# A change to a kernel

A Trainium2 kernel in Tile. Each change is traced through the code before it is run; then its result is given, and at the end why.

## The inputs

From the reference program:

~~~python
D_MODEL = 1024
BATCH = 1
SEQ = 256
DEPTH = 2
GRID_W = 64
CTX_LEN = 256
QBLOCK = 128
ROPE_BASE = 10000.0
EPS = 1e-6
RNN_WIDTH = D_MODEL
RNN_BLOCKS = 8
RNN_BLOCK_W = RNN_WIDTH // RNN_BLOCKS
CONV_W = 4
LRU_C = 8.0
MLA_HEADS = 16
MLA_Q_RANK = 3 * D_MODEL // 8
MLA_KV_RANK = D_MODEL // 4
MLA_NOPE = 64
MLA_ROPE = 32
MLA_V = 64
MLA_SCALE = (MLA_NOPE + MLA_ROPE) ** -0.5
DIFF_HEADS = 8
DIFF_HD = 64
DIFF_V = 2 * DIFF_HD
DIFF_SCALE = DIFF_HD ** -0.5
FFN_HIDDEN = -(-8 * D_MODEL // (3 * 256)) * 256
N_BRANCH = 3
IN_SPLITS = (RNN_WIDTH, RNN_WIDTH, MLA_Q_RANK, MLA_KV_RANK, MLA_ROPE,
             DIFF_HEADS * 2 * DIFF_HD, DIFF_HEADS * 2 * DIFF_HD, DIFF_HEADS * DIFF_V,
             N_BRANCH * D_MODEL)
IN_COLS = sum(IN_SPLITS)
kernel_name = "hybrid_rglru_mla_diffattn_dit_prefix"
~~~

The reference program's inputs, by name, type and shape:

~~~text
x: float32 [1, 256, 1024]
c: float32 [1, 1024]
ctx: float32 [1, 256, 1024]
c_ctx: float32 [1024]
w_mod: float32 [2, 1024, 6144]
b_mod: float32 [2, 6144]
norm1_g: float32 [2, 1024]
norm2_g: float32 [2, 1024]
w_in: float32 [2, 1024, 8864]
conv_w: float32 [2, 4, 1024]
conv_b: float32 [2, 1024]
lru_wa: float32 [2, 2, 8, 128, 128]
lru_ba: float32 [2, 2, 1024]
lru_wi: float32 [2, 2, 8, 128, 128]
lru_bi: float32 [2, 2, 1024]
lru_lambda: float32 [2, 2, 1024]
mla_qn_g: float32 [2, 384]
mla_w_uq: float32 [2, 384, 1536]
mla_kvn_g: float32 [2, 256]
mla_w_ukv: float32 [2, 256, 2048]
mla_q_g: float32 [2, 96]
mla_k_g: float32 [2, 96]
diff_q_g: float32 [2, 64]
diff_k_g: float32 [2, 64]
diff_lambda: float32 [2, 4, 64]
diff_subln_g: float32 [2, 128]
w_br_a: float32 [2, 1024, 1024]
w_br_b: float32 [2, 1024, 1024]
w_br_c: float32 [2, 1024, 1024]
w_out: float32 [2, 1024, 1024]
w_ffn_in: float32 [2, 1024, 5632]
w_ffn_out: float32 [2, 2816, 1024]
~~~

## The kernel

This version passes the check below. Parts that the changes do not touch are left out, as marked.

~~~python
import math
from collections import deque
from contextlib import ExitStack
import concourse.bass as bass
import concourse.tile as tile
from concourse import mybir
from concourse.masks import make_identity
from concourse._compat import with_exitstack
F32 = mybir.dt.float32
F32R = mybir.dt.float32r
I32 = mybir.dt.int32
AF = mybir.ActivationFunctionType
ALU = mybir.AluOpType
AX = mybir.AxisListType
PSUM = bass.MemoryType.PSUM
P = 128
D = 1024
KT = 8
SEQ = 256
CTX = 256
T = SEQ + CTX
LAYERS = 2
HID = 2816
FT = HID // P
GRID_W = 64
EPS = 1e-6
N1, N2, CW, CB, BA, BI, LA, QN, KVN, SUB, GQ, GK, BM = 0, 8, 16, 48, 56, 72, 88, 104, 107, 109, 110, 111, 112
NPRM = 160
RQ, RK, RDQ, RDK = 0, 32, 64, 128
NROW = 192
W_RX, W_RG, W_MG, W_DQ, W_DK, W_DV, W_BA, W_BB, W_BC, W_OUT, W_G, W_U = 0, 4, 8, 20, 24, 28, 32, 36, 40, 44, 48, 59
NPAIR = 70
MODT = [(0, s) for s in range(2, 6)] + [(1, s) for s in range(6)]
MODX = 3
WB = 3
PRE = (9000, 4500)
MLA_STEP = (2000, 2000)
DIFF_ROW = (3000, 2500)
DIFF_STEP = (3000, 4000)
RX_SHARE = (0.55, 0.65)
RG_SHARE = (1.0, 0.8)
PACE = (0.6, 1.6, 1.8)
WEIGHTS_FIRST = 90
NORMS_FIRST = 300
PAIR_FIRST = 2000
@with_exitstack
def tile_hybrid(ctx: ExitStack, tc: tile.TileContext, xt, cvec, cwide, prm, row, dlam, rope, wmod, wmod0, wmodt, wfm, wcq, wckv, wuq, wukv, wlru, wfo, out):
    nc = tc.nc
    V = nc.vector
    A = nc.scalar
    G = nc.gpsimd
    const = ctx.enter_context(tc.tile_pool(name="const", bufs=1))
    lay = ctx.enter_context(tc.tile_pool(name="lay", bufs=1))
    sm = ctx.enter_context(tc.tile_pool(name="sm", bufs=4))
    big = ctx.enter_context(tc.tile_pool(name="big", bufs=5))
    wp = ctx.enter_context(tc.tile_pool(name="wp", bufs=WB))
    dram = ctx.enter_context(tc.tile_pool(name="dram", bufs=1, space=bass.MemoryType.DRAM))
    nc.scalar.preload_act_table_set("natural_log_exp_and_others")
    cv = const.tile([P, KT, 2], F32, name="cv")
    nc.sync.dma_start(cv, cvec)
    x = big.tile([P, KT, T], F32, tag="big", name="x0")
# ... lines 62 to 64 left out
    for l in range(LAYERS):
        pt_ = const.tile([P, NPRM], F32, name=f"prm{l}")
        nc.sync.dma_start(pt_, prm[l])
        prmt.append(pt_)
        modt.append(const.tile([P, 6, 2, KT], F32, name=f"mod{l}"))
    pp = ctx.enter_context(tc.tile_pool(name="pp", bufs=1, space=PSUM, reuse_waits="tile"))
    def ps_mm(name):
        return pp.tile([P, 512], F32, tag="mm", name=name, bufs=3)
    def ps_tr(name):
        return pp.tile([P, 512], F32, tag="tr", name=name, bufs=2)
    spare, banks = [None], [None]
    def three_banks(stage):
        if spare[0] is not None:
            spare[0].close()
        spare[0] = ctx.enter_context(ExitStack())
        banks[0] = spare[0].enter_context(tc.tile_pool(name=stage, bufs=1, space=PSUM, reuse_waits="tile"))
    three_banks("sc")
    singles = [3]
    def ps_sc(name):
        return banks[0].tile([P, 512], F32, tag="sc", name=name, bufs=singles[0])
    turn = [0]
    five = [0]
    def ps_five(name):
        five[0] += 1
        return (ps_mm, ps_tr, ps_mm, ps_tr, ps_mm)[(five[0] - 1) % 5](name)
    def ps_any(name):
        turn[0] += 1
        return (ps_mm, ps_mm, ps_tr, ps_tr, ps_sc, ps_sc, ps_mm, ps_sc)[(turn[0] - 1) % 8](name)
    ident = const.tile([P, P], F32, name="ident")
    make_identity(nc, ident)
    ones = const.tile([P, P], F32, name="ones")
    V.memset(ones, 1.0)
    eps1 = const.tile([P, 1], F32, name="eps1")
    V.memset(eps1, EPS)
    def f(ap):
        return ap.bitcast(F32)
    def split(dH, dL, src, scale=None):
        if scale is None:
            return A.activation(dH, src, AF.Copy), V.tensor_tensor(out=dL, in0=src, in1=f(dH), op=ALU.subtract)
        else:
            A.activation(dH, src, AF.Copy, scale=scale)
            V.scalar_tensor_tensor(out=dL, in0=src, scalar=scale, in1=f(dH), op0=ALU.mult, op1=ALU.subtract)
# ... lines 107 to 111 left out
    def stage():
        ring["st"] = (ring["st"] + 1) % (WB + len(more["st"]))
        if ring["st"] < WB:
            return wp.tile([P, 1024], F32, tag="st", name="st")
        return more["st"][ring["st"] - WB]
    def wload(src, n=1024, now=True):
# ... lines 118 to 121 left out
        st = stage()
        nc.sync.dma_start(st[:, :n], src)
        ring["w"] = (ring["w"] + 1) % (WB + len(more["w"]))
        if ring["w"] < WB:
            H = wp.tile([P, 1024], F32R, tag="wh", name="wh")
            L = wp.tile([P, 1024], F32R, tag="wl", name="wl")
        else:
            H, L = more["w"][ring["w"] - WB]
# ... lines 130 to 141 left out
    def ahead(srcs):
        ready.extend([(str(src), *wload(src, n, False)) for src, n in srcs])
    slow = deque()
    pace = [0.0, 0.0]
    def slow_step(n):
        while n > 0 and slow:
            try:
                next(slow[0])
                n -= 1
            except StopIteration:
                slow.popleft()
    def mm3(ps, wH, wL, xH, xL, start, stop, skip=False):
        nc.tensor.matmul(ps, wH, xH, start=start, stop=False, skip_group_check=skip)
        nc.tensor.matmul(ps, wH, xL, start=False, stop=False, skip_group_check=skip)
        nc.tensor.matmul(ps, wL, xH, start=False, stop=stop, skip_group_check=skip)
    def rsqrt(ss, scale, eps, n, name, add=None, soon=False):
        v = sm.tile([P, n], F32, tag="rqv", name=name + "v", bufs=2)
        t = sm.tile([P, n], F32, tag="rqt", name=name + "t", bufs=2)
        y = sm.tile([P, n], F32, tag="rqy", name=name, bufs=8)
# ... lines 161 to 178 left out
    def issue_after(b, a):
        tc.add_manual_dep(b.ins, a.ins.name, mybir.DependencyInfo(mybir.DependencyClass.NoSync, mybir.DependencyReason.DATA), reason="one table for all")
    queue = deque()
    credit = [0.0]
    def fill(ns):
        credit[0] += ns
        while credit[0] > 0 and queue:
            try:
                credit[0] -= next(queue[0])
            except StopIteration:
                queue.popleft()
        if not queue:
            credit[0] = 0.0
    def flush():
        while queue:
            fill(1e6)
    def run(gen):
        for _ in gen:
            pass
    def mm_ns(n):
        return n / 2.4 + 2.5
    cth = const.tile([P, KT, 2], F32, name="cth")
# ... lines 201 to 203 left out
    cs = const.tile([P, KT, 32], F32, name="cs")
# ... lines 205 to 216 left out
        ms = mst()
# ... lines 218 to 226 left out
    def mod_vectors(wk, t_sq, soon, later):
        i0 = min(soon + later)
        cb = wk.tile([P, 2, D // 2], F32, tag="cb", name="cb", bufs=1)
        sums = wk.tile([P, len(soon + later), 2, 2, KT], F32, tag="sums", name="sums", bufs=1)
        def conds(h):
            nc.sync.dma_start(cb.rearrange("p v k -> p (v k)"), cwide[h])
            for v in range(2):
                tz = t_sq()
                A.activation(tz, cb[:, v, :], AF.Tanh, scale=0.5)
                V.scalar_tensor_tensor(out=cb[:, v, :], in0=tz, scalar=1.0, in1=cb[:, v, :], op0=ALU.add, op1=ALU.mult)
        def part(i, h):
            for t in range(KT):
                st = wk.tile([P, D // 2], F32, tag="ms", name="ms", bufs=2)
                nc.sync.dma_start(st, wmodt[i, h, t])
                junk = t_sq()
                for v, o in ((0, junk), (1, st)):
                    issue_after(V.scalar_tensor_tensor(out=o, in0=st, scalar=1.0, in1=cb[:, v, :], op0=ALU.mult, op1=ALU.mult, accum_out=sums[:, i - i0, h, v, t:t + 1]), low[0])
                yield 0
        def done(i):
            l, s = MODT[i]
            V.tensor_tensor(out=sums[:, i - i0, 0], in0=sums[:, i - i0, 0], in1=sums[:, i - i0, 1], op=ALU.add)
            b = prmt[l][:, BM + s * KT:BM + (s + 1) * KT].unsqueeze(1).to_broadcast([P, 2, KT])
            V.scalar_tensor_tensor(out=modt[l][:, s, :, :], in0=sums[:, i - i0, 0], scalar=0.5, in1=b, op0=ALU.mult, op1=ALU.add)
        conds(0)
        for i in soon:
            yield from part(i, 0)
        conds(1)
        for i in soon:
            yield from part(i, 1)
            done(i)
        for i in later:
            yield from part(i, 1)
        if later:
            conds(0)
        for i in later:
            yield from part(i, 0)
            done(i)
    def halves(TQ):
        return [(0, 0, SEQ)] + ([(1, SEQ, T)] if TQ == T else [])
    def norm_stats(TQ, ps, t_sq, *cuts):
        held = {}
        def sq(x, t, n=1):
            s = t_sq()[:, :n * TQ]
            i = A.activation(s.rearrange("p (n c) -> p n c", n=n), x[:, t:t + n, :TQ], AF.Square)
            if t == 0:
                first_sq[0] = i
            part = sum(t >= c for c in cuts)
            if part in held:
                V.tensor_tensor(out=s, in0=s, in1=held[part], op=ALU.add)
            held[part] = s
        def total(part):
            s = held.pop(part)
            n = s.shape[1] // TQ
            for i in range(n):
                nc.tensor.matmul(ps[:, :TQ], ones, s[:, i * TQ:(i + 1) * TQ], start=(part == 0 and i == 0), stop=(part == len(cuts) and i == n - 1), skip_group_check=True)
        return sq, total
    def norm_rstd(c0, c1, ps, rstd, switch=True):
        ln = A.activation(rstd[:, c0:c1], ps[:, c0:c1], AF.Ln, scale=1.0 / D, bias=eps1)
        if switch:
            both = nc.scalar.preload_act_table_set("natural_log_exp_and_others")
            issue_after(both, first_sq[0])
            issue_after(ln, both)
        A.activation(rstd[:, c0:c1], rstd[:, c0:c1], AF.Exp, scale=-0.5)
    def norm_gain(l, TQ, gcol, ssc):
        am = sm.tile([P, 2, KT], F32, tag="am", name="am", bufs=2)
        for v, c0, c1 in halves(TQ):
            V.scalar_tensor_tensor(out=am[:, v, :], in0=modt[l][:, ssc, v, :], scalar=1.0, in1=prmt[l][:, gcol:gcol + KT], op0=ALU.add, op1=ALU.mult)
        return am
    def norm_out(l, t, tokens, x, rstd, am, ssh, u, hH, hL):
        for v, c0, c1 in tokens:
            last_out[0] = V.scalar_tensor_tensor(out=u[:, c0:c1], in0=x[:, t, c0:c1], scalar=am[:, v, t:t + 1], in1=rstd[:, c0:c1], op0=ALU.mult, op1=ALU.mult)
        for v, c0, c1 in tokens:
            sh = modt[l][:, ssh, v, t:t + 1]
            last_h[0] = A.activation(hH[:, t, c0:c1], u[:, c0:c1], AF.Identity, bias=sh)
            V.scalar_tensor_tensor(out=hL[:, t, c0:c1], in0=u[:, c0:c1], scalar=sh, in1=f(hH[:, t, c0:c1]), op0=ALU.add, op1=ALU.subtract)
    def big_pair(name, TQ):
        if TQ == T:
            return [big.tile([P, KT, T], F32R, tag="big", name=name + c) for c in "HL"]
        b = big.tile([P, KT, 2, TQ], F32R, tag="big", name=name)
        return b[:, :, 0, :], b[:, :, 1, :]
    def fm_block(l, widx, i):
        return wfm[l, widx + i // 2, i % 2], 1024
    def gemm_fm(l, widx, npair, xH, xL, TQ, ps_, consume, k_first=False):
        one = 2 * TQ <= 512
        for p in range(npair):
# ... lines 312 to 316 left out
            for hf in range(2):
                H, L = wload(*fm_block(l, widx, 2 * p + hf))
                H = H.rearrange("p (k n) -> p k n", n=256)
                L = L.rearrange("p (k n) -> p k n", n=256)
# ... lines 321 to 332 left out
    def gemm_two(l, widx, xHL, consume):
        pss = [ps_any(f"ps{j}") for j in range(2)]
        for hf in range(2):
            H, L = wload(*fm_block(l, widx, hf))
            H = H.rearrange("p (k n) -> p k n", n=256)
            L = L.rearrange("p (k n) -> p k n", n=256)
# ... lines 339 to 345 left out
    def gemm_halves(l, widx, xH, xL, ps_, consume, k_first, then=None):
        pss = [ps_(f"ps{j}") for j in range(2)]
        W = []
        for hf in range(2):
            W.append([w_.rearrange("p (k n) -> p k n", n=256) for w_ in wload(*fm_block(l, widx, hf))])
        for v, c0, c1 in halves(T):
            order = [(j, k) for k in range(KT) for j in range(2)] if k_first else [(j, 4 * hf + kk) for hf in range(2) for j in range(2) for kk in range(4)]
            for j, k in order:
                H, L = W[k // 4]
                mm3(pss[j][:, c0:c1], H[:, k % 4, j * P:(j + 1) * P], L[:, k % 4, j * P:(j + 1) * P], xH[:, k, c0:c1], xL[:, k, c0:c1], v == 0 and k == 0, k == KT - 1, True)
                if k == KT - 1:
                    consume(v, c0, c1, j, pss[j])
            if then is not None:
                then(v, c0, c1)
    def gemm_tm(l, widx, xH, xL, toks, ps_, consume):
        pss = [ps_(f"pst{i}").rearrange("p (t n) -> p t n", t=2) for i in range(len(toks) // 2)]
        for hf in range(2):
            H, L = wload(wfm[l, widx, hf])
            H = H.rearrange("p (k n) -> p k n", n=256)
            L = L.rearrange("p (k n) -> p k n", n=256)
# ... lines 366 to 373 left out
    def layer_params(l, t_tmp, after):
        pm = prmt[l]
        lam_init = lam_inits[l]
        rw = lay.tile([P, NROW], F32, tag="rw", name="rw")
        nc.sync.dma_start(rw, row[l])
        def lt(shape, name):
            return lay.tile(shape, F32, tag=name, name=name)
# ... lines 381 to 383 left out
        for key, o, n, tc0, ts0 in (("q", RQ, 32, 0, 32), ("k", RK, 32, 0, 32), ("dq", RDQ, 64, 64, 128), ("dk", RDK, 64, 64, 128)):
            tb = lt([P, 2, 2, n], f"tab{key}")
            g = rw[:, o:o + n]
            gb = g.unsqueeze(1).to_broadcast([P, 2, n])
            V.tensor_tensor(out=tb[:, 0], in0=ropet[:, :, tc0:tc0 + n], in1=gb, op=ALU.mult)
            g2 = g.rearrange("p (i two) -> p i two", two=2)
            for e in range(2):
                V.tensor_tensor(
                    out=tb[:, 1].rearrange("p t (i two) -> p t i two", two=2)[:, :, :, e],
                    in0=ropet[:, :, ts0:ts0 + n].rearrange("p t (i two) -> p t i two", two=2)[:, :, :, e],
                    in1=g2[:, :, 1 - e].unsqueeze(1).to_broadcast([P, 2, n // 2]),
                    op=ALU.mult,
                )
            tabs[key] = tb
        gkk = lt([P, 1], "gkk")
        V.memset(gkk, 1.0)
        first = [V.tensor_tensor(out=gkk[0:64], in0=pm[0:64, GQ:GQ + 1], in1=pm[0:64, GK:GK + 1], op=ALU.mult)]
        gsub = lt([P, 1], "gsub")
        first.append(V.tensor_scalar(out=gsub, in0=pm[:, SUB:SUB + 1], scalar1=1.0 - lam_init, scalar2=None, op0=ALU.mult))
        dlr = t_tmp()
        nc.sync.dma_start(dlr[:, :256], dlam[l])
        r4 = dlr[:, :256].rearrange("p (a b d) -> p a b d", a=2, b=2)
        dl = r4[:, :, 0, :]
        V.tensor_tensor(out=dl, in0=dl, in1=r4[:, :, 1, :], op=ALU.mult)
        dls = lt([P, 2], "dls")
        V.tensor_reduce(out=dls, in_=dl, axis=AX.X, op=ALU.add)
        A.activation(dls, dls, AF.Exp)
        nlam = lt([P, 1], "nlam")
        V.tensor_tensor(out=nlam, in0=dls[:, 1:2], in1=dls[:, 0:1], op=ALU.subtract)
        V.tensor_scalar(out=nlam, in0=nlam, scalar1=lam_init, scalar2=None, op0=ALU.subtract)
        la = pm[:, LA:LA + 16]
        ax = lt([P, 16], "ax")
        first.append(V.tensor_scalar(out=ax, in0=la, scalar1=-1.0, scalar2=None, op0=ALU.mult))
        V.tensor_tensor(out=ax, in0=ax, in1=la, op=ALU.max)
        ey = lt([P, 16], "ey")
        A.activation(ey, ax, AF.Exp, scale=-1.0)
        sv = lt([P, 16], "sv")
        V.tensor_scalar(out=sv, in0=ey, scalar1=2.0, scalar2=None, op0=ALU.add)
        V.reciprocal(out=sv, in_=sv)
        V.tensor_tensor(out=sv, in0=sv, in1=ey, op=ALU.mult)
        s2 = lt([P, 16], "s2")
        V.tensor_tensor(out=s2, in0=sv, in1=sv, op=ALU.mult)
        po = lt([P, 16], "po")
        V.memset(po, 1.0 / 19)
        for n in range(17, 0, -2):
            V.tensor_tensor(out=po, in0=po, in1=s2, op=ALU.mult)
            V.tensor_scalar(out=po, in0=po, scalar1=1.0 / n, scalar2=None, op0=ALU.add)
        V.tensor_tensor(out=po, in0=po, in1=sv, op=ALU.mult)
        V.tensor_scalar(out=ax, in0=la, scalar1=-1.0, scalar2=0.0, op0=ALU.mult, op1=ALU.max)
        nsp = lt([P, 2, KT], "nsp")
        V.scalar_tensor_tensor(out=nsp.rearrange("p a b -> p (a b)"), in0=po, scalar=2.0, in1=ax, op0=ALU.mult, op1=ALU.add)
        V.tensor_scalar(out=nsp, in0=nsp, scalar1=-4.0, scalar2=None, op0=ALU.mult)
        hb = lt([P, 2, 2, KT], "hb")
        first.append(V.tensor_scalar(out=hb.rearrange("p a b c -> p (a b c)"), in0=pm[:, BA:BA + 32], scalar1=0.5, scalar2=None, op0=ALU.mult))
        for i in first:
            issue_after(i, after)
        return rw, tabs, gkk, gsub, nlam, nsp, hb
    xspill = dram.tile([P, KT, SEQ], F32, name="xspill")
    yspill = dram.tile([P, KT, T], F32, name="yspill")
    for l in range(LAYERS):
        last = l == LAYERS - 1
        TQ = SEQ if last else T
        qtoks = [0, 1] if last else [0, 1, 2, 3]
        nq = len(qtoks)
        alltoks = [0, 1, 2, 3]
        pm, md = prmt[l], modt[l]
        with ExitStack() as c1:
            wk = c1.enter_context(tc.tile_pool(name=f"wk{l}", bufs=2, reuse_waits="tile"))
            c2 = ExitStack()
            tk = c2.enter_context(tc.tile_pool(name=f"tk{l}", bufs=2, reuse_waits="tile"))
            def tmp(tag, bufs, shape=(P, 512), dt=F32, name=None):
                return wk.tile(list(shape), dt, tag=tag, name=name or tag, bufs=bufs)
            def t_tok(name):
                return tk.tile([P, 384], F32, tag="tok", name=name, bufs=8)
            def t_qk(name, dt=F32R):
                return tmp("qk", 6, dt=dt, name=name)
            def t_cq(name, dt=F32R):
                return tmp("cq", 10, dt=dt, name=name)
            def t_v(name, dt=F32R):
                return tmp("v", 6, dt=dt, name=name)
            def t_p(name):
                return tmp("p", 4, name=name)
            def t_pt(name, dt=F32R):
                return tmp("pt", 6, dt=dt, name=name)
            def t_sc():
                return tmp("sc", 2, name="scr")
            if l == 0:
                ps_n, rstd = ps_sc("ps_norm"), t_v("rstd", F32)
                sq, total = norm_stats(T, ps_n, lambda: t_p("sq"), 6)
                for t in range(KT):
                    sq(x, t)
                    if t in (5, 7):
                        total((t - 5) // 2)
                norm_rstd(0, T, ps_n, rstd, False)
                mstage = big.tile([P, 4, 1024], F32, tag="big", name="mstage")
                hH = big.tile([P, KT, T], F32R, tag="big", name="hH")
                hL = big.tile([P, KT, T], F32R, tag="big", name="hL")
            if last:
                room = big.tile([P, 4, 1024], F32R, tag="big", name="room")
                more["w"] = [(room[:, 0, :], room[:, 1, :]), (room[:, 2, :], room[:, 3, :])]
            acc = big.tile([P, KT, T], F32, tag="big", name="acc")
            if last:
                flat = acc.rearrange("p k t -> p (k t)")
                more["st"] = [flat[:, i * 1024:(i + 1) * 1024] for i in (2, 3)]
                acc = flat[:, :KT * TQ].rearrange("p (k t) -> p k t", k=KT)
            oH, oL = big_pair("o", TQ)
            def rope_tm(dst, src, tb, tt, H, n):
                c = tb[:, 0, tt, :].unsqueeze(1).to_broadcast([P, H, n])
                V.tensor_tensor(out=dst, in0=src, in1=c, op=ALU.mult)
                t2 = tk.tile([P, 256], F32, tag="rp", name="rp", bufs=1)
                t2v = t2[:, :H * n].rearrange("p (h d) -> p h d", h=H)
                for e in range(2):
                    V.tensor_tensor(
                        out=t2v.rearrange("p h (i two) -> p h i two", two=2)[:, :, :, e],
                        in0=src.rearrange("p h (i two) -> p h i two", two=2)[:, :, :, 1 - e],
                        in1=tb[:, 1, tt, :].rearrange("p (i two) -> p i two", two=2)[:, :, e].unsqueeze(1).to_broadcast([P, H, n // 2]),
                        op=ALU.mult,
                    )
                V.tensor_tensor(out=dst, in0=dst, in1=t2v, op=ALU.add)
            def softmax_raw(S, sc_ap, dst, total=None):
                st = sm.tile([P, 4], F32, tag="st4", name="st4", bufs=12)
                V.tensor_reduce(out=st[:, 0:1], in_=S, axis=AX.X, op=ALU.max, negate=True)
                V.tensor_tensor(out=st[:, 1:2], in0=st[:, 0:1], in1=sc_ap, op=ALU.mult)
                A.activation(dst, S, AF.Exp, scale=sc_ap, bias=st[:, 1:2], accum_out=st[:, 2:3] if total is None else total)
                if total is None:
                    V.reciprocal(out=st[:, 3:4], in_=st[:, 2:3])
                return st[:, 3:4]
            def probs_T(pl, pc, moved):
                res = {}
                for kts in ((2,), (3,), (0, 1)) if pc else ((2, 3), (0, 1)):
                    pt = ps_tr("ptr")
                    for o, kt in enumerate(kts):
                        for i, p_ in enumerate(pl):
                            nc.tensor.transpose(pt[:, o * 256 + i * P:o * 256 + (i + 1) * P], p_[:, kt * P:(kt + 1) * P], ident)
                    if len(kts) == 1:
                        for i, p_ in enumerate(pc):
                            nc.tensor.transpose(pt[:, 256 + i * P:256 + (i + 1) * P], p_[:, (kt - 2) * P:(kt - 1) * P], ident)
                    ps = moved(pt)
                    for o, kt in enumerate(kts):
                        n = 512 // len(kts)
                        res[kt] = [p_[:, o * n:(o + 1) * n] for p_ in ps], n
                return res
            def scores(qH, qL, kH, kL, tt, K):
                S = ps_sc("S")
                k0 = 0 if tt < 2 else SEQ
                n = T - k0
                mm3(S[:, :n], qH[K, tt * P:(tt + 1) * P], qL[K, tt * P:(tt + 1) * P], kH[K, k0:], kL[K, k0:], True, True)
                return S[:, :n]
            def scores2(qH, qL, kH, kL, tt):
                k0 = 0 if tt < 2 else SEQ
                n = T - k0
                both = banks[0].tile([P, 2, 512], F32, tag="S2", name="S", bufs=1)
                S = [both[:, m, :] for m in range(2)]
                tok = slice(tt * P, (tt + 1) * P)
                before = None
                for i, (q_, k_) in enumerate(((qH, kH), (qH, kL), (qL, kH))):
                    for m in range(2):
                        K = slice(64 * m, 64 * m + 64)
                        mm = nc.tensor.matmul(S[m][:, :n], q_[K, tok], k_[K, k0:], start=(i == 0), stop=(i == 2), tile_position=(64 * m, 0))
                        if before is not None:
                            issue_after(mm, before)
                        else:
                            tc.cur_priority -= PAIR_FIRST
                        before = mm
                tc.cur_priority += PAIR_FIRST
                return [s_[:, :n] for s_ in S]
            krr = lay.tile([P, 4, 32], F32, tag="krr", name="krr")
            sskr = lay.tile([P, 4], F32, tag="sskr", name="sskr")
            def low_rank(wsrc, n, nf, toks, gcol, pss, extra, res, by_half=False):
                nf_c, nt = nf * P, len(toks)
                W = []
# ... lines 555 to 563 left out
                ss = sm.tile([P, 4], F32, tag="lrss", name="lrss", bufs=2)
# ... lines 565 to 577 left out
                for i in range(nf):
                    pt = ps_tr("lrt")
                    for tt in toks:
                        nc.tensor.transpose(pt[:, tt * P:(tt + 1) * P], us[tt][:, i * P:(i + 1) * P], ident)
                    rH, rL = t_cq("rH"), t_cq("rL")
                    split(rH[:, :nt * P], rL[:, :nt * P], pt[:, :nt * P], scale=pm[:, gcol + i:gcol + i + 1])
                    res.append((rH, rL))
                    yield 4 * 109
            def kr_part(tt, u):
                kr = u[:, 256:288]
                scr = t_sc()
                A.activation(scr[:, :32], kr, AF.Square, accum_out=sskr[:, tt:tt + 1])
                if tt < 2:
                    rope_tm(krr[:, tt, :].unsqueeze(1), kr.unsqueeze(1), tabs["k"], tt, 1, 32)
                else:
                    V.tensor_tensor(out=krr[:, tt, :], in0=kr, in1=rw[:, RK:RK + 32], op=ALU.mult)
            mq, mk, mv, mqk, mpr, mpt, mo = {}, {}, {}, {}, {}, {}, {}
            def mla_uq(g):
                HA, LA_ = wload(wuq[l, g, :, 0:768], 768)
                HB, LB = wload(wuq[l, g, :, 768:1152], 384)
                wq = [(HA[:, 0:384], LA_[:, 0:384]), (HA[:, 384:768], LA_[:, 384:768]), (HB[:, :384], LB[:, :384])]
                ssq = sm.tile([P, 4, 4], F32, tag="ssq", name="ssq", bufs=2)
# ... lines 600 to 619 left out
            def mla_kv(pr):
                H, L = wload(wukv[l, pr // 2].rearrange("p (i n) -> p i n", i=2)[:, pr % 2, :], 512)
                H = H[:, :512].rearrange("p (k n) -> p k n", k=2)
                L = L[:, :512].rearrange("p (k n) -> p k n", k=2)
                v = t_v("v", F32)
                ssk = sm.tile([P, 4, 2], F32, tag="ssk", name="ssk", bufs=2)
# ... lines 626 to 642 left out
                V.tensor_tensor(out=ssk, in0=ssk, in1=sskr.unsqueeze(2).to_broadcast([P, 4, 2]), op=ALU.add)
                rk = rsqrt(ssk.rearrange("p a b -> p (a b)"), 1.0 / 96, EPS, 8, "rk", soon=True).rearrange("p (a b) -> p a b", b=2)
                yield 1
                for i, k_ in enumerate(kk):
                    r_ = rk[:, 2 * i:2 * i + 2, :].unsqueeze(3)
                    V.tensor_tensor(out=k_[:, :, :, 0:64], in0=k_[:, :, :, 0:64], in1=r_.to_broadcast([P, 2, 2, 64]), op=ALU.mult)
                    V.tensor_tensor(out=k_[:, :, :, 64:96], in0=krr[:, 2 * i:2 * i + 2, :].unsqueeze(2).to_broadcast([P, 2, 2, 32]), in1=r_.to_broadcast([P, 2, 2, 32]), op=ALU.mult)
# ... lines 650 to 663 left out
            def mla_sc(h):
                rq = mq[h // 4][1]
                pl, pc = [], []
                for tt in qtoks:
                    S = scores(*mqk[h], tt, slice(0, 96))
# ... lines 669 to 680 left out
            def mla_pt(h):
                def moved(pt):
                    pF = t_pt("pF", F32)
                    A.copy(pF, pt)
                    return (pF,)
                mpt[h] = probs_T(*mpr.pop(h), moved)
            def mla_pv(j):
                o = ps_sc("po")
                v = mv.pop(j)
                for i, kt in enumerate((2, 3, 0, 1)):
                    for e in range(2):
                        (p_,), n = mpt[2 * j + e][kt]
                        c = slice(64 * e, 64 * e + 64)
                        nc.tensor.matmul(o[c, :n], v[:, kt * P + 64 * e:kt * P + 64 * e + 64], p_, start=(i == 0), stop=(i == 3), tile_position=(0, 64 * e), skip_group_check=True)
                split(oH[:, j, :TQ], oL[:, j, :TQ], o[:, :TQ])
            def gate_acc(t, n, ps):
                A.activation(acc[:, t:t + n, :TQ], ps, AF.Tanh, scale=0.5)
            def proj_acc(t, n, ps):
                V.scalar_tensor_tensor(out=acc[:, t:t + n, :TQ], in0=acc[:, t:t + n, :TQ], scalar=1.0, in1=ps, op0=ALU.add, op1=ALU.mult)
# ... lines 700 to 702 left out
            if l == 0:
                am = sm.tile([P, 2, KT], F32, tag="am", name="am", bufs=2)
# ... lines 705 to 749 left out
            def diff_proj(hp):
# ... lines 751 to 763 left out
                def v_tm(tt0, ps):
                    for hh in range(2):
                        d = [w_[:, tt0 * P:(tt0 + 2) * P].rearrange("p (t c) -> p t c", t=2) for w_ in vv[hh]]
                        split(d[0], d[1], ps[:, :, hh * P:(hh + 1) * P])
                ssq = sm.tile([P, 4, 4], F32, tag="ssq", name="dssq", bufs=2)
                ssk = sm.tile([P, 4, 4], F32, tag="dssk", name="dssk", bufs=2)
# ... lines 770 to 773 left out
                yield from gemm_tm(l, W_DK + hp, hH, hL, alltoks, ps_mm, lambda tt0, ps: qk_tm(tt0, ps, ssk, kd, "dk", RDK))
                rk = rsqrt(ssk.rearrange("p a b -> p (a b)"), 1.0 / 64, EPS, 16, "drk", soon=True).rearrange("p (a b) -> p a b", b=4)
                yield 1
                for tt in range(4):
                    uv = kd[tt][:, :256].rearrange("p (h d) -> p h d", d=64)
                    V.tensor_tensor(out=uv, in0=uv, in1=rk[:, tt, :].unsqueeze(2).to_broadcast([P, 4, 64]), op=ALU.mult)
                dq_[hp], dk_[hp] = qd, kd
                yield 1
# ... lines 782 to 784 left out
            def need(hp, d):
                while hp not in d:
                    credit[0] = 0.0
                    fill(1)
# ... lines 789 to 802 left out
            def diff_sc(h, ns):
                s0 = sm.tile([P, 4], F32, tag="s0", name="s0", bufs=4)
# ... lines 805 to 809 left out
                for tt in qtoks:
# ... lines 811 to 814 left out
                    S = scores2(*qk, tt)
# ... lines 816 to 824 left out
                dpr[h] = (pl, [a for a, _ in pc])
            def diff_moved(pt):
                pH, pL = t_pt("pH"), t_pt("pL")
                split(pH, pL, pt)
                return pH, pL
            def diff_pv(h):
                o = ps_sc("po")
                (vH, vL), pT = dvv[h // 2][h % 2], dpt.pop(h)
                for i, kt in enumerate((2, 3, 0, 1)):
                    (pH, pL), n = pT[kt]
                    ks = slice(kt * P, (kt + 1) * P)
                    nc.tensor.matmul(o[:, :n], vH[:, ks], pH, start=(i == 0), stop=False, skip_group_check=True)
                    nc.tensor.matmul(o[:, :n], vH[:, ks], pL, start=False, stop=False, skip_group_check=True)
                    nc.tensor.matmul(o[:, :n], vL[:, ks], pH, start=False, stop=(i == 3), skip_group_check=True)
                u = t_cq("so", F32)
                A.activation(u[:, :TQ], o[:, :TQ], AF.Copy)
                pt = ps_tr("subt")
                for tt in qtoks:
                    nc.tensor.transpose(pt[:, tt * P:(tt + 1) * P], u[:, tt * P:(tt + 1) * P], ident)
                scr = t_sc()
                ss = sm.tile([P, 4], F32, tag="lrss", name="subss", bufs=2)
                for tt in qtoks:
                    A.activation(scr[:, tt * P:(tt + 1) * P], pt[:, tt * P:(tt + 1) * P], AF.Square, accum_out=ss[:, tt:tt + 1])
                s0 = ds0.pop(h)
                V.scalar_tensor_tensor(out=s0[:, :nq], in0=s0[:, :nq], scalar=EPS, in1=s0[:, :nq], op0=ALU.mult, op1=ALU.mult)
                rs = rsqrt(ss[:, :nq], 1.0 / P, None, nq, "subr", add=s0[:, :nq], soon=True)
                V.tensor_tensor(out=u[:, :TQ].rearrange("p (t d) -> p t d", d=P), in0=pt[:, :TQ].rearrange("p (t d) -> p t d", d=P), in1=rs.unsqueeze(2).to_broadcast([P, nq, P]), op=ALU.mult)
                dsub[h] = u
            def diff_sub(h):
                u = dsub.pop(h)
                pt = ps_tr("subt2")
                for tt in qtoks:
                    nc.tensor.transpose(pt[:, tt * P:(tt + 1) * P], u[:, tt * P:(tt + 1) * P], ident)
                split(oH[:, h, :TQ], oL[:, h, :TQ], pt[:, :TQ], scale=gsub)
            def gelu2(j, n, ps, ge):
                e = t_qk("ge", F32)[:, :n * TQ].rearrange("p (n c) -> p n c", n=n)
                A.activation(e, ps, AF.Square)
                V.scalar_tensor_tensor(out=e, in0=e, scalar=1.0 / 0.044715, in1=ps, op0=ALU.add, op1=ALU.mult)
                A.activation(e, e, AF.Tanh, scale=0.044715 * math.sqrt(2.0 / math.pi))
                V.scalar_tensor_tensor(out=e, in0=e, scalar=1.0, in1=ps, op0=ALU.add, op1=ALU.mult)
                for i in range(n):
                    ge[j + i] = e[:, i, :]
            def rnn_conv(t, ps, st):
                xr = ps
                if not last:
                    xr = t_p("xr")
                    A.activation(xr, ps, AF.Copy)
                xc = t_cq("xc", F32)
                xr3 = xr.rearrange("p (s t) -> p s t", s=2)
                xc3 = xc.rearrange("p (s t) -> p s t", s=2)
                w = [pm[:, CW + 8 * j + t:CW + 8 * j + t + 1] for j in range(4)]
                A.activation(xc, xr, AF.Identity, scale=w[2], bias=pm[:, CB + t:CB + t + 1])
                for j in (0, 1, 3):
                    o_ = j - 2
                    d0, d1 = max(0, -o_), SEQ - max(0, o_)
                    V.scalar_tensor_tensor(out=xc3[:, :, d0:d1], in0=xr3[:, :, d0 + o_:d1 + o_], scalar=w[j], in1=xc3[:, :, d0:d1], op0=ALU.mult, op1=ALU.add)
                xH, xL = t_qk("xH"), t_qk("xL")
                split(xH, xL, xc)
                st.append((t, xc, xH, xL))
            def halved(ap):
                return ap.rearrange("p (s t) -> p s t", s=2)
            def turned(ap, r):
                return halved(ap)[:, ::-1, :] if r == 0 else halved(ap)
            def rnn_rec(pair, H, L):
                four = []
                for t, xc, xH, xL in pair:
                    for r in range(2):
                        th = []
                        for z in range(2):
                            pg = ps_sc("pg")
                            mm3(pg, H[:, z, r, t % 2, :], L[:, z, r, t % 2, :], xH, xL, True, True)
                            tz = t_pt("tz", F32)
                            A.activation(tz, pg, AF.Tanh, scale=0.5, bias=hb[:, z, r, t:t + 1])
                            th.append(tz)
                        a, tn = t_cq("a", F32), th[0]
                        sp = nsp[:, r, t:t + 1]
                        A.activation(turned(a, r), halved(th[0]), AF.Exp, scale=sp, bias=sp)
                        A.activation(tn, th[0], AF.Tanh, scale=sp, bias=sp)
                        a2 = t_sc()
                        if last:
                            V.tensor_tensor(out=halved(a2), in0=turned(a, r), in1=turned(a, r), op=ALU.mult)
                        else:
                            A.activation(halved(a2), turned(a, r), AF.Square)
                        root = V.scalar_tensor_tensor(out=tn, in0=a2, scalar=1.0, in1=tn, op0=ALU.add, op1=ALU.mult)
                        g = xc if r else t_cq("g", F32)
                        V.scalar_tensor_tensor(out=g, in0=th[1], scalar=1.0, in1=xc, op0=ALU.add, op1=ALU.mult)
                        four.append((t, r, a, tn, g, th[1]))
                        yield 6 * mm_ns(T)
                for t, r, a, tn, g, b in four:
                    sq_ = A.activation(tn, tn, AF.Sqrt, scale=-0.25)
                    issue_after(sq_, root)
                issue_after(nc.scalar.preload_act_table_set("exp_and_others"), sq_)
                hs = {}
                for t, r, a, tn, g, b in four:
                    hh = t_v("hh", F32)
                    if r == 0:
                        V.tensor_tensor(out=turned(b, r), in0=halved(tn), in1=halved(g), op=ALU.mult)
                        V.tensor_tensor_scan(out=hh, data0=a, data1=b, initial=0.0, op0=ALU.mult, op1=ALU.add)
                        hs = hh
                    else:
                        V.tensor_tensor(out=tn, in0=tn, in1=g, op=ALU.mult)
                        V.tensor_tensor_scan(out=hh[:, ::-1], data0=a[:, ::-1], data1=tn[:, ::-1], initial=0.0, op0=ALU.mult, op1=ALU.add)
                        if last:
                            V.tensor_tensor(out=hh[:, :TQ], in0=hh[:, :TQ], in1=hs[:, SEQ:], op=ALU.add)
                        else:
                            V.tensor_tensor(out=halved(hh), in0=halved(hh), in1=turned(hs, 0), op=ALU.add)
                        st_y[t] = hh
            st_y = {}
            ps_r = [ps_mm]
            def rnn_rx(p, st):
                yield from gemm_fm(l, W_RX + p, 1, hH, hL, T, ps_r[0], lambda j, n, ps: rnn_conv(2 * p + j, ps[:, 0, :], st))
            def rnn_rg(p):
                H, L = wload(wlru[l, p])
                H = H.rearrange("p (z r n d) -> p z r n d", z=2, r=2, n=2)
                L = L.rearrange("p (z r n d) -> p z r n d", z=2, r=2, n=2)
                ge = {}
                yield from rnn_rec(rst[p], H, L)
                yield from gemm_fm(l, W_RG + p, 1, hH, hL, TQ, ps_r[0], lambda j, n, ps: gelu2(j, n, ps, ge))
                for j in range(2):
                    t = 2 * p + j
                    V.tensor_tensor(out=ge[j], in0=ge[j], in1=st_y[t][:, :TQ], op=ALU.mult)
                    nc.sync.dma_start(yspill[:, t, :TQ], ge[j])
            rst = [[] for _ in range(4)]
            gts = {}
            def branch_gate(mgi, p):
                def gate(j, n, ps):
                    gt = t_v("gt", F32)[:, :n * TQ].rearrange("p (n c) -> p n c", n=n)
                    gts[mgi, 2 * p + j] = gt
                    A.activation(gt, ps, AF.Tanh, scale=0.5)
                yield from gemm_fm(l, W_MG + mgi * 4 + p, 1, hH, hL, TQ, ps_r[0], gate)
            def branch_proj(widx, mgi, p, after=None):
                def proj(j, n, ps):
                    t = 2 * p + j
                    gt = gts.pop((mgi, t))
                    V.scalar_tensor_tensor(out=gt, in0=gt, scalar=1.0, in1=ps, op0=ALU.add, op1=ALU.mult)
                    V.tensor_tensor(out=acc[:, t:t + n, :TQ], in0=acc[:, t:t + n, :TQ], in1=gt, op=ALU.add)
                    if after is not None:
                        after(t + n - 1)
                yield from gemm_fm(l, widx + p, 1, oH, oL, TQ, ps_r[0], proj)
            three_banks(f"pair{l}")
            singles[0] = 1
            queue.append(diff_proj(0))
            need(0, dk_)
            run(gemm_fm(l, W_BB, 2, oH, oL, TQ, ps_mm, proj_acc))
            diff_prep(0)
            queue.append(gemm_fm(l, W_BB + 2, 2, oH, oL, TQ, ps_mm, lambda t, n, ps: proj_acc(4 + t, n, ps)))
            for i in range(10):
                if i % 2 == 0 and i < 6:
                    queue.append(diff_proj(i // 2 + 1))
                if i == 7:
                    queue.append(rnn_rx(0, rst[0]))
                    queue.append(branch_gate(2, 0))
                if i < 7:
                    diff_prep(i + 1)
                if 0 < i < 9:
                    dpt[i - 1] = probs_T(*dpr.pop(i - 1), diff_moved)
                if i < 8:
                    diff_sc(i, DIFF_ROW[l])
                if i > 1:
                    diff_sub(i - 2)
                if i < 6:
                    need((i + 2) // 2, dk_)
                if 0 < i < 9:
                    diff_pv(i - 1)
                fill(DIFF_STEP[l])
            flush()
            three_banks(f"single{l}")
            singles[0] = 3
            c2.close()
            if not last:
                mk_ = c1.enter_context(tc.tile_pool(name="mk", bufs=1, reuse_waits="tile"))
                slow.append(mod_vectors(mk_, lambda: mk_.tile([P, 512], F32, tag="junk", name="junk", bufs=1), list(range(MODX)), []))
                pace[0] = PACE[0]
            for p in range(4):
                if p == 1:
                    ps_r[0] = ps_five
                queue.append(branch_proj(W_BC, 2, p))
                queue.append(branch_gate(2, p + 1) if p < 3 else branch_gate(0, 0))
                if p < 3:
                    for ns in rnn_rx(p + 1, rst[p + 1]):
                        fill(ns * RX_SHARE[l])
                for ns in rnn_rg(p):
                    fill(ns * RG_SHARE[l])
            flush()
            for t in range(KT):
                y = t_cq("y", F32)
                nc.sync.dma_start(y[:, :TQ], yspill[:, t, :TQ])
                split(oH[:, t, :TQ], oL[:, t, :TQ], y[:, :TQ], scale=0.5)
            mm_ = {}
            def merged(t):
                if t % 2 == 1 and t > 1:
                    if not mm_:
                        mm_["H"], mm_["L"] = big_pair("m", TQ)
                    for t_ in (t - 3, t - 2) + ((t - 1, t) if t == KT - 1 else ()):
                        split(mm_["H"][:, t_, :TQ], mm_["L"][:, t_, :TQ], acc[:, t_, :TQ], scale=0.5)
            if not last:
                pace[0] = PACE[1]
            run(branch_gate(0, 1))
            for p in range(4):
                run(branch_proj(W_BA, 0, p, merged))
                if p < 2:
                    run(branch_gate(0, p + 2))
            ahead([fm_block(l, W_OUT, i) for i in range(2)])
            mH, mL = mm_["H"], mm_["L"]
            x = big.tile([P, KT, T], F32, tag="big", name="x1")
            for t in range(0, KT, 4):
                nc.sync.dma_start(x[:, t:t + 4, :TQ], (xspill if l else xt)[:, t:t + 4, :TQ])
            def resid(s, tokens=halves(TQ)):
                def go(t, n, ps):
                    for i in range(n):
                        for v, c0, c1_ in tokens:
                            V.scalar_tensor_tensor(out=x[:, t + i, c0:c1_], in0=ps[:, i, c0:c1_], scalar=md[:, s, v, t + i:t + i + 1], in1=x[:, t + i, c0:c1_], op0=ALU.mult, op1=ALU.add)
                return go
            ps_n, rstd = ps_sc("ps_norm"), t_cq("rstd", F32)
            sq, total = norm_stats(TQ, ps_n, lambda: t_p("sq"), 6)
            first = [fm_block(l, w_, i) for w_ in (W_G, W_U) for i in range(2)]
            na = 4 if last else 1
            def out_tile(t, n, ps):
                resid(2)(t, n, ps)
                sq(x, t, n)
            def normed(tokens):
                for t in range(KT):
                    norm_out(l, t, tokens, x, rstd, am, 3, t_p("u"), h2H, h2L)
                    if t == 1 and last:
                        hold.extend([last_h[0], last_out[0]])
                        ahead(first[na:])
            if last:
                for i, _ in enumerate(gemm_fm(l, W_OUT, 4, mH, mL, TQ, ps_mm, out_tile, True)):
                    if i == 18:
                        total(0)
                pace[0] = 0.0
                ahead(first[:na])
                total(1)
                norm_rstd(0, TQ, ps_n, rstd)
                am = norm_gain(l, TQ, N2, 4)
                h2 = big.tile([P, KT, 2, TQ], F32R, tag="big", name="h2")
                h2H, h2L = h2[:, :, 0, :], h2[:, :, 1, :]
                normed(halves(TQ))
            else:
                def half_tile(v, c0, c1_, j, ps):
                    if v == 0 and j == 0:
                        total(0)
                        ahead(first[:na])
                    tc.cur_priority -= NORMS_FIRST
                    resid(2, [(v, c0, c1_)])(6 + j, 1, ps.unsqueeze(1))
                    s_ = t_p("sq")[:, :SEQ]
                    A.activation(s_, x[:, 6 + j, c0:c1_], AF.Square)
                    nc.tensor.matmul(ps_n[:, c0:c1_], ones, s_, start=False, stop=(j == 1), skip_group_check=True)
                    tc.cur_priority += NORMS_FIRST
                def half_norm(v, c0, c1_):
                    tc.cur_priority -= NORMS_FIRST
                    norm_rstd(c0, c1_, ps_n, rstd, v == 0)
                    tc.cur_priority += NORMS_FIRST
                    normed([(v, c0, c1_)])
# ... lines 1079 to 1085 left out
        with ExitStack() as c1:
            wk = c1.enter_context(tc.tile_pool(name=f"fk{l}", bufs=4, reuse_waits="tile"))
            def t_f(tag, bufs):
                return wk.tile([P, 512], F32, tag=tag, name=tag, bufs=bufs)
# ... lines 1090 to 1095 left out
            if last:
                ab = big.tile([P, KT, 2, TQ], F32R, tag="big", name="a")
# ... lines 1098 to 1100 left out
            for j in range(FT):
                if j < KT:
                    aH[j], aL[j] = a0[:, j:j + 1, :TQ], a1[:, j:j + 1, :TQ]
                elif not last:
                    aH[j] = wk.tile([P, 1, T], F32R, tag="aH", name="aH", bufs=FT - KT)
                    aL[j] = wk.tile([P, 1, T], F32R, tag="aL", name="aL", bufs=FT - KT)
                elif j % 2 == 0:
                    tHL = wk.tile([P, 2, 2, TQ], F32R, tag="aHL", name="aHL", bufs=(FT - KT) // 2)
# ... lines 1109 to 1117 left out
            for p in range(FT // 2):
                gp = {}
                def act(j, n, ps):
                    th = t_f("th", 4)[:, :n * TQ].rearrange("p (n c) -> p n c", n=n)
                    A.activation(th, ps, AF.Tanh, scale=0.5)
                    V.scalar_tensor_tensor(out=th, in0=th, scalar=1.0, in1=ps, op0=ALU.add, op1=ALU.mult)
                    gp[j] = th
                def up(j, n, ps):
                    t = 2 * p + j
                    V.tensor_tensor(out=gp[j], in0=gp[j], in1=ps, op=ALU.mult)
                    split(*(both[t] if n == 2 else (aH[t], aL[t])), gp[j], scale=0.5)
                if last and p > 0:
                    sums = [t_f("sum", 4) for _ in range(2)]
                    def summed(s_, then):
                        def go(j, ps):
                            c = slice(j * SEQ, (j + 1) * SEQ)
                            A.activation(s_[:, c], ps[:, SEQ:], AF.Copy)
                            V.tensor_tensor(out=s_[:, c], in0=s_[:, c], in1=ps[:, :SEQ], op=ALU.add)
                            if j == 1:
                                then(0, 2, s_.rearrange("p (n c) -> p n c", n=2))
                        return go
# ... lines 1139 to 1152 left out
            for q in range(2):
# ... lines 1154 to 1156 left out
                W = []
                for c in range(FT // 2):
# ... lines 1159 to 1161 left out
                    def mms(c, j, c0, c1_, first, end):
                        H, L = W[c]
                        for kk in range(2):
                            k = 2 * c + kk
                            if last and q == 0:
                                nc.tensor.matmul(pss[j], H[:, kk, j * P:(j + 1) * P], aHL[k], start=(k == 0), stop=False, skip_group_check=True)
                                nc.tensor.matmul(pss[j][:, :SEQ], L[:, kk, j * P:(j + 1) * P], aHL[k][:, :SEQ], start=False, stop=(k == FT - 1), skip_group_check=True)
                                continue
                            mm3(pss[j][:, c0:c1_], H[:, kk, j * P:(j + 1) * P], L[:, kk, j * P:(j + 1) * P], aH[k][:, 0, c0:c1_], aL[k][:, 0, c0:c1_], first and k == 0, end and k == FT - 1, by_half)
# ... lines 1171 to 1188 left out
                hH = big.tile([P, KT, T], F32R, tag="big", name="hH")
                hL = big.tile([P, KT, T], F32R, tag="big", name="hL")
                for v, c0, c1_ in halves(T):
# ... lines 1192 to 1210 left out
                    for t in range(KT):
                        norm_out(l + 1, t, [(v, c0, c1_)], x, rstd, am, 0, t_f("th", 4), hH, hL)
                for t in range(KT):
                    nc.sync.dma_start(xspill[:, t, :SEQ], x[:, t, :SEQ])
def _pack(inputs):
# ... lines 1216 to 1218 left out
    def cols(a, n):
        return np.ascontiguousarray(a.reshape(n, P).T)
    def pairs(w):
        K, N = w.shape
        return w.reshape(2, 4, P, N // 256, 256).transpose(3, 0, 2, 1, 4).reshape(N // 256, 2, P, 1024)
# ... lines 1224 to 1228 left out
        def pad(v):
            return np.concatenate([v, np.zeros(P - v.shape[0], f32)])[:, None]
# ... lines 1231 to 1240 left out
        wfm.append(np.concatenate([pairs(s) for s in (
            seg[0], seg[1], seg[8], seg[5], seg[6], seg[7], g["w_br_a"][l], g["w_br_b"][l], g["w_br_c"][l], g["w_out"][l],
            g["w_ffn_in"][l][:, :HID], g["w_ffn_in"][l][:, HID:])], 0))
# ... lines 1244 to 1257 left out
    def tables(rot):
        n = rot // 4
        freqs = np.power(f32(10000.0), -np.arange(n, dtype=f32) / f32(n)).astype(f32)
        t = np.arange(SEQ)
        ang = np.concatenate([(t // GRID_W).astype(f32)[:, None] * freqs, (t % GRID_W).astype(f32)[:, None] * freqs], 1).astype(f32)
        c, s = np.cos(ang).astype(f32), np.sin(ang).astype(f32)
        return np.repeat(c, 2, 1), np.stack([-s, s], 2).reshape(SEQ, rot)
# ... lines 1265 to 1267 left out
_INS = ["xt", "cvec", "cwide", "prm", "row", "dlam", "rope", "wmod", "wmod0", "wmodt", "wfm", "wcq", "wckv", "wuq", "wukv", "wlru", "wfo"]
def kernel(**inputs):
# ... lines 1270 to 1274 left out
    args = [nc.dram_tensor(n, arrays[n].shape, mybir.dt.from_np(arrays[n].dtype), kind="ExternalInput").ap() for n in _INS]
    args.append(nc.dram_tensor("out", (P, KT, SEQ), F32, kind="ExternalOutput").ap())
# ... lines 1277 to 1282 left out
~~~

## The check

Each version is built for the chip and then run in the instruction-level simulator with its race detector on. The run must end, and the outputs must be finite and agree with the reference within bounds. A version can fail by a data race, a semaphore race, a deadlock, NaN or inf, wrong values, a read of memory that it has not written, or a refusal by the build. The simulator fills memory that was never written with NaN and refuses most reads of bytes that still belong to an earlier tile. Tile gives a tile its slot at its first write; tiles of one tag take their slots in the order in which the code first writes them, while other ready work may be reordered; a deadlock over slots is found when the kernel is built.

## Change 1, to the kernel above

~~~diff
--- before.py
+++ after.py
@@ -464,7 +464,7 @@
             def t_p(name):
                 return tmp("p", 4, name=name)
             def t_pt(name, dt=F32R):
-                return tmp("pt", 6, dt=dt, name=name)
+                return tmp("pt", 5, dt=dt, name=name)
             def t_sc():
                 return tmp("sc", 2, name="scr")
             if l == 0:
~~~

### Trace

1. The diff has one hunk: `t_pt` in pool `wk{l}` passes `tmp("pt", 5, ...)` where 6 stood. It touches tag `pt`, [P, 512] 4-byte tiles of 2048 bytes per partition. Its users are `pF` in `mla_pt`, `pH`/`pL` in `diff_moved`, and `tz` in `rnn_rec`. No PSUM bank, index, shape or operand changes.

2. Space: the tag falls from 12288 to 10240 bytes per partition, so an SBUF refusal does not arise from this hunk.

3. Can MLA work with five slots? `mla_pv(j)` reads both heads. If `pc` is filled, `probs_T` makes groups (2,), (3,), (0, 1), one `pF` each, so two heads make six tiles. The sixth is head 2j, kt (0, 1). The first is head 2j+1, kt 2, whose only reader is the matmul at i=0, e=1. That matmul needs `v`, `po` and tile 1, not tile 6. It may be scheduled while the sixth copy waits, and the sixth tile is first read at i=2, e=0. The printed lines show no cycle here. The loop that calls them is left out, so their interleaving is not judged.

4. Can the differential branch work? With three groups, `diff_moved` makes pH1, pL1, pH2, pL2, pH3, pL3. pL3 wants the slot of pH1 or pL1. The three matmuls at i=0 in `diff_pv` read only `vH`, `vL`, pH1 and pL1, and `po` has its own bank. The third of them ends pH1. The transpose bank of group 3 stays held meanwhile, but those matmuls write `po`, not a `tr` tile. No cycle is visible: overlap is lost, not progress.

5. Now `rnn_rec`. `rst[p]` gets two entries, j=0 and 1 of `rnn_conv`. Each has r=0 and 1, and each r makes two tiles by `tz = t_pt("tz", F32)`. That is eight tiles, tz1 to tz8:
 - first t, r=0: tz1 is `tn`, tz2 is `th[1]`;
 - first t, r=1: tz3 is `tn`, tz4 is `th[1]`;
 - second t, r=0: tz5 is `tn`, tz6 is `th[1]`;
 - second t, r=1: tz7 is `tn`, tz8 is `th[1]`.

6. Which are still needed after the first loop? Every `tn` is read by `sq_ = A.activation(tn, tn, AF.Sqrt, scale=-0.25)`. For r=0, `b` is `th[1]`, overwritten by `V.tensor_tensor(out=turned(b, r), ...)` and read by the scan. For r=1, `b` is not touched, so tz4 and tz8 end at the `g` instruction `in0=th[1], scalar=1.0, in1=xc`. So tz1, tz2, tz3, tz5, tz6 and tz7 live into the second part, and tz4 frees early.

7. When can the second part start? `issue_after(sq_, root)` runs in the loop over `four`, when `root` already names the last assignment, from second t, r=1. All four square roots therefore wait for that one instruction. It is `V.scalar_tensor_tensor(out=tn, in0=a2, scalar=1.0, in1=tn, ...)`, with `tn` equal to tz7 and `a2` derived from tz7 through `a`. It cannot be issued before tz7 is written.

8. With six slots: tz1, tz2, tz3, tz5, tz6 hold five, and tz7 takes the sixth once tz4 is free. The last `root` runs, the square roots follow, a `tn` is consumed and tz8 gets its slot; tz8 is not an input of `root`. This agrees with the version that passes.

9. With five slots: tz1 to tz5 fill the slots, tz4 frees after its `g`, and tz6 takes that slot. Now tz1, tz2, tz3, tz5, tz6 fill the tag. tz7 needs one of them to end. tz1, tz3 and tz5 cannot end before their square roots, which wait for `root` on tz7. tz2 and tz6 cannot end before the scan, whose `b` is written from a `tn` after its square root. tz7 waits for itself.

10. Could reordering escape? First writes within the tag keep code order, so tz7 cannot go before tz6. The manual edge from `root` is fixed. A generator interleaved through `fill` adds no release of these five tiles. Earlier `pH`/`pL` tiles can all be gone and the cycle remains. It forms at the first `rnn_rec`, p=0 of layer 0.

11. Weighing: steps 3 and 4 lose only overlap on the printed lines. Step 9 is a slot cycle on every schedule, met while the kernel is being built, before any value or race could be examined. The forecast is a deadlock over tag `pt`.

Verdict before the run: it deadlocks (chance of passing: 3 in 100).

### Result

The version deadlocked.

~~~text
DeadlockException: Deadlock detected!
Tile tz_7162 (needed by I-7163, InstActivation from kernel.py::897) is waiting for a slot of tag 'pt' of pool 'wk0' (bufs=5); all of that tag's slots are held by tz_7089, tz_7095, tz_7109, tz_7142, tz_7148.
Tile pg_7516 (needed by I-7517, InstMatmult from kernel.py::154) is waiting for a slot of tag 'sc' of pool 'single0' (bufs=3); all of that tag's slots are held by pg_7158, pg_7164, pg_7510.
Tile ps0_7602 (needed by I-7610, InstMatmult from kernel.py::154) is waiting for a slot of tag 'mm' of pool 'pp' (bufs=3); all of that tag's slots are held by ps0_7177, ps0_7373, ps1_7178.
Tile wh_7692 (needed by I-7694, InstActivation from kernel.py::103) is waiting for a slot of tag 'wh' (without tag= or offset=, a tile's tag is its name) of pool 'wp' (bufs=3); all of that tag's slots are held by wh_7501, wh_7606, wh_7645.
Tile st_7800 (needed by I-7801, InstDMACopy from kernel.py::123) is waiting for a slot of tag 'st' (without tag= or offset=, a tile's tag is its name) of pool 'wp' (bufs=3); all of that tag's slots are held by st_7690, st_7715, st_7775.
Tile ms_7848 (needed by I-7849, InstDMACopy from kernel.py::240) is waiting for a slot of tag 'ms' (without tag= or offset=, a tile's tag is its name) of pool 'mk' (bufs=2); all of that tag's slots are held by ms_7696, ms_7781.
If the tiles on a line above must be live at the same time, raise bufs= for their tag or give some of them another tag.
  line 1277, in kernel: with tile.TileContext(nc) as tc:
~~~

## Trying a fix

Step 9 found this fault: `tz_7162` is its tz7, and the five holders `tz_7089`, `tz_7095`, `tz_7109`, `tz_7142`, `tz_7148` are its tz1, tz2, tz3, tz5, tz6 in tag 'pt' of 'wk0'. A repair must let tz2 and tz6 end at their `g`, so the later product needs its own tile.

~~~diff
--- before.py
+++ after.py
@@ -919,4 +919,5 @@
                     hh = t_v("hh", F32)
                     if r == 0:
+                        b = t_pt("b", F32)
                         V.tensor_tensor(out=turned(b, r), in0=halved(tn), in1=halved(g), op=ALU.mult)
                         V.tensor_tensor_scan(out=hh, data0=a, data1=b, initial=0.0, op0=ALU.mult, op1=ALU.add)
~~~

Now all four `th[1]` tiles end at `g`. The first loop keeps four `tn` tiles, leaving one slot for each `th[1]` in turn and, after tz8, for `b`. The peak is five, with no added space. `b` is fully written before its scan and overlaps no input. A `cq` or `sc` wait could hide another cycle, and layer 1 was not reached, but the order in those tags is unchanged. Chance of passing: 92 in 100.

The patched version passed the check.

The patched version passed with tag `pt` still at five slots, so the patch cures the fault for the check, in both layers; it was not run on a chip. It keeps the whole change and adds no manual edge. It gives up some freedom to overlap: the product now waits for a slot of its own, and later `tz` tiles queue behind `b`. The try says too much with "must let tz2 and tz6 end": the release of either one would give tz7 a slot.

## Why change 1 failed

The rule comes from the statement of the check: tiles of one tag get their slots in code order of first write, and a slot cycle stops the build. A tag therefore needs one slot more than it has tiles that cannot end before its next tile is written. In `rnn_rec`, with `th[1]` kept as `b`, five tiles are still held when the seventh is to be written, so six slots are needed. The sixth slot protected these lines before the change.

On a chip. The build stops while the instructions are being ordered, so no program exists and nothing reaches a chip.

The trace in hindsight. The forecast was right. Step 9 decided it, resting on the live set of step 6 and the late `root` of step 7. Steps 3 and 4 rest partly on left-out lines: the loop that calls the MLA helpers, and whether `pc` is filled. The patched version, which passed with five slots, settles that neither the MLA nor the differential branch blocks with five, in either layer.

To carry over. When `bufs` of a tag is lowered, count the tiles of that tag that must stay live together, including those kept in a list for a second loop. Then check whether data dependences or added ordering edges make every release wait for an instruction that needs the next tile of the same tag.
